# Hybrid layer with S5, forgetting-attention and HGRN branches, gated and merged

A Trainium2 kernel in Tile, and a series of changes to it. Each change is traced through the code, then its result is given.

The kernel normalizes `x`, transposes it into `hT_hi` and `hT_lo`, and computes every projection as three matmuls over high and low parts (`mm3`), some of them through Strassen products. The S5, forgetting-attention and HGRN branches are Python generators, and letter strings such as `"fssfssfs"` decide how their steps are interleaved when the instructions are emitted. TensorE accumulates into the PSUM pools `ps` and `sm`, four slots each, and ScalarE and VectorE evacuate them; weights stream in on the sync queue, through `wp` and, for the Strassen products, `sw`, and results needed later are parked in DRAM by `keep`. SBUF is shared through tags with few buffers (`h0`, `h1`, `s0`, `s1`) and through pools opened and closed as stacks on a left and a right side. Data dependencies between tiles, slot reuse within a tag and a few `tc.keep_in_program_order` calls order the engines.

## The inputs

The reference program's inputs, by name, type and shape:

~~~text
x: float32 [1, 512, 2048]
norm_g: float32 [1, 2048]
w_in: float32 [1, 2048, 16392]
b_gate: float32 [1, 6144]
fox_bf: float32 [1, 8]
hg_lb: float32 [1, 1024]
hg_norm_g: float32 [1, 1024]
s5_a_re: float32 [1, 64, 64]
s5_a_im: float32 [1, 64, 64]
s5_log_dt: float32 [1, 64]
s5_b_re: float32 [1, 64, 64, 16]
s5_b_im: float32 [1, 64, 64, 16]
s5_c_re: float32 [1, 64, 16, 64]
s5_c_im: float32 [1, 64, 16, 64]
s5_d: float32 [1, 1024]
s5_w_glu: float32 [1, 1024, 2048]
w_br_a: float32 [1, 1024, 2048]
w_br_b: float32 [1, 1024, 2048]
w_br_c: float32 [1, 1024, 2048]
w_out: float32 [1, 2048, 2048]
final_g: float32 [2048]
~~~

## The kernel

This version passes the check below. Parts that the changes do not touch are left out, as marked.

~~~python
import math
from contextlib import ExitStack
import concourse.bass as bass
import concourse.tile as tile
from concourse import mybir
from concourse._compat import with_exitstack
F32 = mybir.dt.float32
F32R = mybir.dt.float32r
BF16 = mybir.dt.bfloat16
I32 = mybir.dt.int32
U8 = mybir.dt.uint8
AF = mybir.ActivationFunctionType
ALU = mybir.AluOpType
MULT, ADD, SUB, MAX, MIN = ALU.mult, ALU.add, ALU.subtract, ALU.max, ALU.min
P = 128
T = 512
NT = T // P
D = 2048
KD = D // P
W = 1024
KW = W // P
H = 8
EPS = 1e-6
CHUNK = 64
NCH = T // CHUNK
K2, T2 = KD // 2, T // 2
LEVELS = (1, 2, 4, 8, 16, 32, 64)
NPAIR = 32
QP = 4
NQ = NPAIR // QP
L = 4
NC = T // L
AHEAD = 200
NEG = -1.0e30
MAGIC = 12582912.0
# ... lines 36 to 41 left out
PI_CLAMP = 3.1415925
GELU_S = math.sqrt(2.0 / math.pi)
@with_exitstack
def hybrid_kernel(ctx: ExitStack, tc: tile.TileContext, a: dict, out: bass.AP, dbg=None):
    nc = tc.nc
    V, S, G, TE = nc.vector, nc.scalar, nc.gpsimd, nc.tensor
    tt, ts, stt = V.tensor_tensor, V.tensor_scalar, V.scalar_tensor_tensor
    const = ctx.enter_context(tc.tile_pool(name="const", bufs=1))
    wp = ctx.enter_context(tc.tile_pool(name="wp", bufs=2))
    ps = ctx.enter_context(tc.tile_pool(name="ps", bufs=4, space=bass.MemoryType.PSUM))
    sm = ctx.enter_context(tc.tile_pool(name="sm", bufs=4, space=bass.MemoryType.PSUM))
    def acc(name):
        return ps.tile([P, 512], F32, tag="acc", name=name)
    def small(name):
        return sm.tile([P, 512], F32, tag="small", name=name)
    def load_const(key, shape, dt=F32, pool=const):
        t = pool.tile(shape, dt, name=key + "_t")
        nc.gpsimd.dma_start(t, a[key])
        return t
    early = {}
    def split(src, hi, lo):
        S.copy(hi, src)
        tt(lo, src, hi.bitcast(F32), SUB)
    def stream(key, g, k0, nk, n, dst=None):
        if (key, g, k0) in early:
            return early.pop((key, g, k0))
        with tc.high_priority(offset=AHEAD):
            raw = wp.tile([P, nk, n], F32, tag="wraw", name="wraw", bufs=3)
            nc.sync.dma_start(raw, a[key][g][:, k0 * n:(k0 + nk) * n].rearrange("p (k n) -> p k n", k=nk))
            if dst is None:
                hi = wp.tile([P, nk, n], F32R, tag="whi", name="whi", bufs=2)
                lo = wp.tile([P, nk, n], F32R, tag="wlo", name="wlo", bufs=2)
# ... lines 74 to 76 left out
        return hi, lo
    def mm3(o, wh, wl, mh, ml, first, last, swap=False):
        if swap:
            wh, wl, mh, ml = mh, ml, wh, wl
        for i, (l_, r_) in enumerate(((wh, mh), (wh, ml), (wl, mh))):
            TE.matmul(o, l_, r_, start=first and i == 0, stop=last and i == 2)
    def proj_cm(key, g, nk_all, mh, ml, mk=acc, n=256, order=None):
        step = 1024 // n
        outs = [mk(f"{key}{g}_{c}") for c in range(n // P)]
        order = order or range(0, nk_all, step)
        for k0 in order:
            hi, lo = stream(key, g, k0, step, n)
            for c, o in enumerate(outs):
                cs = slice(c * P, (c + 1) * P)
                for k in range(step):
                    mm3(o, hi[:, k, cs], lo[:, k, cs], mh(k0 + k), ml(k0 + k),
                        k0 == order[0] and k == 0, k0 == order[-1] and k == step - 1)
        return outs
    def proj_tm(key, g, nk_all, sh, sl, n, mk=acc, step=4):
        outs = [mk(f"{key}{g}_{t}") for t in range(NT)]
        for k0 in range(0, nk_all, step):
            hi, lo = stream(key, g, k0, step, n)
            for t, o in enumerate(outs):
                for k in range(step):
                    mm3(o[:, :n], hi[:, k, :], lo[:, k, :], sh(k0 + k, t), sl(k0 + k, t),
                        k0 + k == 0, k0 + k == nk_all - 1, swap=True)
        return outs
    def rsqrt(pool, o, x, n):
        r = pool.tile([P, n], F32, tag="rsq_r", name="rsq_r")
        t = pool.tile([P, n], F32, tag="rsq_t", name="rsq_t")
        S.activation(r, x, AF.Ln)
        S.activation(r, r, AF.Exp, scale=-0.5)
        tt(t, r, r, MULT)
        tt(t, t, x, MULT)
        ts(t, t, -0.5, 1.5, MULT, ADD)
        tt(o, r, t, MULT)
    def cmul(o_r, o_i, a_r, a_i, b_r, b_i, t1, t2):
        tt(t1, a_r, b_r, MULT)
        tt(t2, a_i, b_i, MULT)
        tt(o_r, t1, t2, SUB)
        tt(t1, a_r, b_i, MULT)
        tt(t2, a_i, b_r, MULT)
        tt(o_i, t1, t2, ADD)
    def use_ln_exp():
        tc.keep_in_program_order(S.preload_act_table_set("natural_log_exp_and_others"))
    ident = const.tile([P, P], F32, name="ident")
    nc.scalar.dma_start(ident, a["c_ident"])
    ones = const.tile([P, P], F32, name="ones")
    V.memset(ones, 1.0)
    use_ln_exp()
    L_, R_ = "left", "right"
    def pool(name, side):
        cm = tc.tile_pool(name=name, bufs=1, side=side)
        return cm.__enter__(), lambda: cm.__exit__(None, None, None)
    par = const.tile([P, 3, NPAIR], F32, name="par")
    nc.scalar.dma_start(par, a["s5_par"])
    dcol = const.tile([32, NPAIR], F32, name="dcol")
    nc.scalar.dma_start(dcol, a["s5_dskip"])
    bg = const.tile([P, 3, KD], F32, name="bg")
    hp = ctx.enter_context(tc.tile_pool(name="hp", bufs=1))
    dp = ctx.enter_context(tc.tile_pool(name="dp", bufs=1, space=bass.MemoryType.DRAM))
    hT_hi = hp.tile([P, KD, T], F32R, tag="h0", name="hT_hi")
    hT_lo = hp.tile([P, KD, T], F32R, tag="h1", name="hT_lo")
    tf, end_tf = pool("tf", R_)
    T_hi = [tf.tile([P, K2, T2], F32R, name=f"T_hi{i}") for i in range(4)]
    T_lo = [tf.tile([P, K2, T2], F32R, name=f"T_lo{i}") for i in range(4)]
    xp, end_xp = pool("xp", R_)
    ng = const.tile([P, KD], F32, name="ng")
    xs = xp.tile([P, NT, D], F32, name="xs")
    with tc.high_priority():
        for t in range(NT):
            nc.sync.dma_start(xs[:, t], a["x"][t * P:(t + 1) * P, :])
    nc.scalar.dma_start(ng, a["norm_g"])
    for t in range(NT):
        sq = T_lo[t].rearrange("p k t -> p (k t)")
        ss = xp.tile([P, 1], F32, name="ss", bufs=NT)
        rs = xp.tile([P, 1], F32, name="rs", bufs=NT)
        S.activation(sq, xs[:, t], AF.Square, accum_out=ss)
        ts(ss, ss, 1.0 / D, EPS, MULT, ADD)
        rsqrt(xp, rs, ss, 1)
        for q in range(4):
            sl = slice(q * 512, (q + 1) * 512)
            last = ts(xs[:, t, sl], xs[:, t, sl], rs, None, MULT)
    tc.keep_in_program_order(last)
    for k in (0, K2):
        raw = wp.tile([P, 4, 256], F32, tag="wraw", name="wraw", bufs=3)
        tc.keep_in_program_order(nc.sync.dma_start(
            raw, a["w_sg"][0][:, k * 256:(k + 4) * 256].rearrange("p (k n) -> p k n", k=4)))
        hi = wp.tile([P, 4, 256], F32R, tag="whi", name="whi", bufs=2)
        lo = wp.tile([P, 4, 256], F32R, tag="wlo", name="wlo", bufs=2)
        tc.keep_in_program_order(S.copy(hi, raw))
        tc.keep_in_program_order(tt(lo, raw, hi.bitcast(F32), SUB))
        early["w_sg", 0, k] = hi, lo
    def b_half(k, l):
        return xs[:, 2 * l:2 * l + 2, k * P:(k + 1) * P]
    for k in [k0 + d for k0 in (0, 4) for d in (*range(4), *range(K2, K2 + 4))]:
        pt = small("pt")
        for t in range(NT):
            TE.transpose(pt[:, t * P:(t + 1) * P], xs[:, t, k * P:(k + 1) * P], ident)
        hi = S.activation(hT_hi[:, k], pt, AF.Copy, scale=ng[:, k:k + 1])
        lo = stt(hT_lo[:, k], pt, ng[:, k:k + 1], hT_hi[:, k].bitcast(F32), MULT, SUB)
        if k == 0:
            tc.keep_in_program_order(hi)
            tc.keep_in_program_order(lo)
        S.activation(xs[:, :, k * P:(k + 1) * P], pt.rearrange("p (t n) -> p t n", t=NT), AF.Copy,
                     scale=ng[:, k:k + 1])
    def h_sums():
        tp = lambda v: v.rearrange("p (l n) -> p l n", l=2)
        for k in range(K2):
            b11, b12, b21, b22 = (b_half(k + K2 * j, l) for j in range(2) for l in range(2))
            t1, t2, t3, t4 = ts_ = [xp.tile([P, T2], F32, name=f"t{i}") for i in range(4)]
            for o, x, y in ((t1, b12, b11), (t3, b22, b12), (t2, b22, tp(t1)), (t4, tp(t2), b21)):
                G.tensor_tensor(tp(o), x, y, SUB)
            for i, t_ in enumerate(ts_):
                S.copy(T_hi[i][:, k], t_)
                tt(T_lo[i][:, k], t_, T_hi[i][:, k].bitcast(F32), SUB)
    nc.scalar.dma_start(bg, a["b_gate"])
    def hh(k):
        return hT_hi[:, k, :]
    def hl(k):
        return hT_lo[:, k, :]
    def hth(k, t):
        return hT_hi[:, k, t * P:(t + 1) * P]
    def htl(k, t):
        return hT_lo[:, k, t * P:(t + 1) * P]
    kept = {}
    def keep(key, g, t_):
        d = kept[key, g] = dp.tile([P, 2, T], F32, name=f"keep_{key}{g}")
        nc.scalar.dma_start(d.rearrange("p i t -> p (i t)"), t_)
    def fetch(pl, key, g, i=None, tag="kept", bufs=2):
        with tc.high_priority(offset=AHEAD):
            t_ = pl.tile([P, 2, T] if i is None else [P, T], F32, tag=tag, name=tag, bufs=bufs)
            nc.gpsimd.dma_start(t_, kept[key, g] if i is None else kept[key, g][:, i])
        return t_
    def silu2(key, g, z, o):
        for c in range(2):
            th = gw.tile([P, T], F32, name="th")
            S.activation(th, z[c], AF.Tanh, scale=0.5)
            stt(o[:, c], th, 1.0, z[c], ADD, MULT)
        keep(key, g, o.rearrange("p c t -> p (c t)"))
    def gate(n, g, z):
        for c in range(2):
            d = 2 * g + c
            S.activation(z[:, c], z[:, c], AF.Tanh, scale=0.5, bias=bg[:, "abc".index(n), d:d + 1])
        keep("mg" + n, g, z.rearrange("p c t -> p (c t)"))
    gw, end_gw = pool("gw", L_)
    for g in range(3):
        z = gw.tile([P, 2, T], F32, tag="z", name="z", bufs=2)
        silu2("sg", g, proj_cm("w_sg", g, KD, hh, hl, order=(0, 8, 4, 12)), z)
        if g == 0:
            h_sums()
    end_xp()
    ts(bg, bg, 0.5, None, MULT)
    sw, end_sw = pool("sw", R_)
    count = {"form": 0, "prod": 0}
    def strassen(key, g, n=256, slots=False):
        def bh(j, l):
            ks, tl_ = slice(j * K2, (j + 1) * K2), slice(l * T2, (l + 1) * T2)
            return hT_hi[:, ks, tl_], hT_lo[:, ks, tl_]
        a_ = {}
        gt = G.tensor_tensor
        def raw(i, j):
            if j not in a_:
                a_[j] = t_ = sw.tile([P, K2 * 256], F32, name="raw", bufs=3)
                if n == 256:
                    nc.sync.dma_start(t_, a[key][g][:, j * K2 * 256:(j + 1) * K2 * 256])
                    t_ = t_.rearrange("p (k i n) -> p i k n", i=2, n=P)
                else:
                    t_ = t_.rearrange("p (i k n) -> p i k n", i=2, n=P)
                    for b in range(2):
                        nc.sync.dma_start(t_[:, b], a[key][2 * g + b][:, j * K2 * P:(j + 1) * K2 * P]
                                          .rearrange("p (k n) -> p k n", n=P))
                a_[j] = t_
            return a_[j][:, i]
        def sum_(n, x, y, op, o=None):
            a_[n] = wp.tile([P, K2, P], F32, tag="wraw", name=n, bufs=3) if o is None else o
            gt(a_[n], x, y, op)
        def form(n):
# ... lines 255 to 265 left out
            hi = pl.tile([P, K2, P], F32R, tag="whi", name="whi", bufs=nb)
            lo = pl.tile([P, K2, P], F32R, tag="wlo", name="wlo", bufs=nb)
            split(src, hi, lo)
            return hi, lo
        def prod(n, b):
            with tc.high_priority(offset=AHEAD):
                hi, lo = form(n)
            count["prod"] += 1
            o = (acc if count["prod"] % 2 else small)("r")[:, :T2]
            for k in range(K2):
                mm3(o, hi[:, k], lo[:, k], b[0][:, k], b[1][:, k], k == 0, k == K2 - 1)
            return o
        def tf_(i):
            return T_hi[i], T_lo[i]
        def half(nm):
            return sw.tile([P, T2], F32, tag=nm, name=nm)
        p1, u2, u3 = half("p1"), half("u2"), half("u3")
        o = gw.tile([P, 2, T], F32, tag="z", name="z", bufs=2)
        def end(i, l, x, y, op):
            if slots:
                d = o[:, i].rearrange("p (t c) -> p c t", t=L)[:, l * (NC // 2):(l + 1) * (NC // 2)]
                x, y = (v.rearrange("p (c t) -> p c t", t=L) for v in (x, y))
            else:
                d = o[:, i, l * T2:(l + 1) * T2]
            tt(d, x, y, op)
# ... lines 291 to 316 left out
    def s5_gen(sp, y_s):
        N = NPAIR
        def tl(nm, shape=None, **kw):
            return sp.tile(shape or [P, N], F32, name=nm, **kw)
        Z = [tl(f"Z{i}", [P, QP, L, 2, 16]) for i in range(2)]
        CA = [tl(f"CA{i}", [P, QP, L + 1, 2, 16]) for i in range(2)]
        TZ = tl("TZ", [P, QP, L, 32])
        EX = [tl(f"EX{i}", [P, QP, NC + 1]) for i in range(2)]
# ... lines 325 to 328 left out
        k_ = sp.tile([P, N], I32, name="k_")
# ... lines 330 to 385 left out
        NU = 7
        u_r, u_i = tl("u_r", [P, NU, N]), tl("u_i", [P, NU, N])
        w_r, w_i, v_r, v_i = tl("w_r"), tl("w_i"), tl("v_r"), tl("v_i")
        def unit(o_r, o_i, x_r, x_i):
            tt(t1, x_r, x_r, MULT)
            tt(t2, x_i, x_i, MULT)
            tt(t1, t1, t2, ADD)
            ts(t1, t1, -0.5, 1.5, MULT, ADD)
            tt(o_r, x_r, t1, MULT)
            tt(o_i, x_i, t1, MULT)
# ... lines 396 to 403 left out
        def su(q):
            U = tl("U", [P, QP, NC], bufs=2)
            z = kept["su", q // 2][:, q % 2].rearrange("(j r) (t c) -> t r j c", j=QP, t=L)
            for t in range(L):
                nc.gpsimd.dma_start(U[32 * (L - 1 - t):32 * (L - t)], z[t])
            return U
        def out_(q, ga):
            pt = small("s5yt")
            for t in range(L):
                TE.transpose(pt[:, t * P:(t + 1) * P], ga[:, t * P:(t + 1) * P], ident)
            S.activation(y_s[:, q].rearrange("p (c t) -> p t c", t=L),
                         pt.rearrange("p (t c) -> p t c", t=L), AF.Copy, scale=0.5)
        TA, TB = tl("TA", [P, QP, NC]), tl("TB", [P, QP, NC])
        def tables(q):
# ... lines 418 to 446 left out
            PH = [tl(f"PH{i}", [P, QP, NC]) for i in range(2)]
# ... lines 448 to 461 left out
        def matrices(q):
            js = slice(q * QP, (q + 1) * QP)
            VIN = [tl(f"VIN{i}", [P, QP, P]) for i in range(2)]
# ... lines 465 to 481 left out
            for s in range(1, L):
                S.copy(TZ[32 * (L - 1 - s):32 * (L - s), :, s:L, :], TZ[96:, :, 0:L - s, :])
            return VIN
        U_next = su(0)
        for q in range(NQ + 1):
            if q < NQ:
                PH, R4 = tables(q)
                yield
            if q > 0:
                out_(q - 1, ga)
            if q == NQ:
                return
            VIN = matrices(q)
            yield
            U, U_next = U_next, su(q + 1) if q + 1 < NQ else None
            pv = [small("s5pv"), small("s5pv")]
            for i in range(2):
                for j in range(QP):
                    TE.matmul(pv[i][:, j * P:(j + 1) * P], VIN[i][:, j], U[:, j], start=True, stop=True)
            vr, vi = (p.rearrange("p (j n) -> p j n", j=QP) for p in pv)
            WV = [tl(f"WV{i}", [P, QP, NC]) for i in range(2)]
            tt(TA, PH[0], vr, MULT)
            tt(TB, PH[1], vi, MULT)
            tt(WV[0], TA, TB, ADD)
            tt(TA, PH[0], vi, MULT)
            tt(TB, PH[1], vr, MULT)
            tt(WV[1], TA, TB, SUB)
            r4f = R4.rearrange("p j n -> p (j n)")
            for i in range(2):
                wf = WV[i].rearrange("p j n -> p (j n)")
                V.tensor_tensor_scan(wf, r4f, wf, 0.0, MULT, ADD)
            cmul(EX[0][:, :, 1:], EX[1][:, :, 1:], PH[0], PH[1], WV[0], WV[1], TA, TB)
            yield
            py = small("s5py")
            for j in range(QP):
                o = py.rearrange("p (t j c) -> p j t c", t=L, j=QP)[:, j]
                TE.matmul(o, U[:, j], TZ[:, j].rearrange("p s c -> p (s c)"), start=True, stop=False)
                for i in range(2):
                    TE.matmul(o, EX[i][:, j, 0:NC], CA[i][:, j, 1:].rearrange("p s g c -> p (s g c)"),
                              start=False, stop=i == 1)
            ga = tl("ga", [P, QP * NC])
            S.activation(ga, py, AF.Square)
            ts(ga, ga, 0.044715, 1.0, MULT, ADD)
            tt(ga, ga, py, MULT)
            S.activation(ga, ga, AF.Tanh, scale=GELU_S)
            stt(ga, ga, 1.0, py, ADD, MULT)
            yield
    def fox_gen(fp, c_s):
        tri = load_const("c_tri", [P, P], pool=fp)
        cmask = load_const("c_cmask", [P, P], pool=fp)
        cmask_bf = fp.tile([P, P], BF16, name="cmask_bf")
        ident_bf = fp.tile([P, P], BF16, name="ident_bf")
        V.tensor_copy(cmask_bf, cmask)
        V.tensor_copy(ident_bf, ident)
        bf = fp.tile([P, H], F32, name="bf")
        nc.gpsimd.dma_start(bf, a["fox_bf"].partition_broadcast(P))
        scale = float(P) ** -0.5
        def values(p):
            v_ps = proj_tm("w_fv", p, KD, hth, htl, 258)
            v_s = fp.tile([P, NT, 256], F32, name="v_s", bufs=2)
            fx = fp.tile([P, NT, 2], F32, name="fx")
# ... lines 543 to 545 left out
            ls, z, z2, pl = (fp.tile([P, NT, 2], F32, name=n, bufs=2) for n in ("ls", "lz", "lz2", "lp"))
            stt(z, fx, -1.0, fx, MULT, MIN)
            S.activation(z, z, AF.Exp)
            ts(z2, z, 2.0, None, ADD)
            V.reciprocal(z2, z2)
            tt(z, z, z2, MULT)
            tt(z2, z, z, MULT)
            ts(pl, z2, 1.0 / 17, None, MULT)
            for c in (15, 13, 11, 9, 7, 5, 3):
                stt(pl, pl, 1.0 / c, z2, ADD, MULT)
            stt(pl, pl, 1.0, z, ADD, MULT)
            ts(ls, fx, 0.0, None, MIN)
            stt(ls, pl, -2.0, ls, MULT, ADD)
            lsp = fp.tile([P, NT, 2], F32, name="lsp", bufs=2)
            V.memset(lsp[:, 0], 0.0)
# ... lines 561 to 563 left out
            return v_s, ls, lsp
        def queries(h):
            q_ps, = proj_cm("w_fq", h, KD, hh, hl, n=P)
            q_s = fp.tile([P, T], F32, name="q_s", bufs=2)
            S.activation(q_s, q_ps, AF.Copy, scale=scale)
            return q_s
        def keys(h):
            k_ps, = proj_cm("w_fk", h, KD, hh, hl, n=P)
            k_s = fp.tile([P, T], F32, name="k_s", bufs=2)
            S.copy(k_s, k_ps)
            return k_s
        nv = values(0)
        yield
        nq = queries(0)
        yield
        nk = keys(0)
        yield
        for h in range(H):
            i = h % 2
            q_s, k_s = nq, nk
            gs = fetch(fp, "fg", h // 2, i)
            if i == 0:
                v_s, ls, lsp = nv
# ... lines 587 to 589 left out
                ct = fp.tile([P, NT, 2], F32, name="ct")
                V.tensor_copy(ct, pc[:, 0:8].rearrange("p (t h) -> p t h", h=2))
            dg = fp.tile([P, NT, P], F32, name="dg")
# ... lines 593 to 595 left out
            pr = [fp.tile([P, (t + 1) * P], F32, name=f"pr{t}") for t in range(NT)]
            mx = fp.tile([P, NT], F32, name="mx")
            sums = fp.tile([P, NT], F32, name="sums")
# ... lines 599 to 613 left out
            if h + 1 < H:
# ... lines 615 to 619 left out
                nq = queries(h + 1)
                yield
            PT = [fp.tile([P, T - j * P], F32, name=f"PT{j}") for j in range(NT)]
            for j in range(NT):
                pt = small("pt2")
                for t in range(j, NT):
                    TE.transpose(pt[:, t * P:(t + 1) * P], pr[t][:, j * P:(j + 1) * P], ident)
                S.copy(PT[j], pt[:, j * P:])
            yield
            if h + 1 < H:
                nk = keys(h + 1)
                yield
            po = small("po")
            for j in range(NT):
                TE.matmul(po[:, j * P:], v_s[:, j, i * P:(i + 1) * P], PT[j], start=j == 0, stop=j == NT - 1)
            stt(c_s[:, h], po, 0.5, gs, MULT, MULT)
            yield
    def hgrn_gen(gp, a_s):
        reset = load_const("c_reset", [P, T], pool=gp)
        lm = gp.tile([P, len(LEVELS), P], U8, name="lm")
        for n0 in (0, 4):
            n = min(4, len(LEVELS) - n0)
            lmf = gp.tile([P, T], F32, tag="X", name="lmf", bufs=3)
            nc.gpsimd.dma_start(lmf[:, :n * P], a["c_levels"][:, n0 * P:(n0 + n) * P])
            V.tensor_copy(lm[:, n0:n0 + n], lmf[:, :n * P].rearrange("p (n s) -> p n s", s=P))
        lb_in = load_const("hg_lb", [P, H], pool=gp)
        hng = load_const("hg_norm_g", [P, H], pool=gp)
        lb, tmp, a_lb, l1m, dlm = (gp.tile([P, H], F32, name=n) for n in ("lb", "lbt", "a_lb", "l1m", "dlm"))
        use_ln_exp()
        tt(tmp, lb_in, lb_in, SUB)
        S.activation(tmp, tmp, AF.Exp)
        V.reciprocal(lb, tmp)
        tt(tmp, tmp, lb, MULT)
        tt(lb, tmp, tmp, SUB)
        ts(a_lb, lb, 2.0 ** -64, None, MAX)
        S.activation(a_lb, a_lb, AF.Ln)
        ts(tmp, lb, 0.0, NEG, ALU.is_le, MULT)
        tt(a_lb, a_lb, tmp, ADD)
        S.activation(l1m, lb, AF.Ln, scale=-1.0, bias=1.0)
        tt(dlm, l1m, a_lb, SUB)
        def t5(nm, **kw):
            return gp.tile([P, T], F32, tag=nm, name=nm, **kw)
        def decays(h):
            hc = slice(h, h + 1)
            z = fetch(gp, "hf", h // 2, h % 2, tag="z")
            e, ls, k = t5("e"), t5("ls"), t5("k", bufs=2)
            S.activation(e, z, AF.Abs)
            S.activation(e, e, AF.Exp, scale=-1.0)
            S.activation(e, e, AF.Ln, bias=1.0)
            stt(ls, z, 0.0, e, MIN, SUB)
            tt(k, ls, z, SUB)
            S.activation(k, k, AF.Exp, bias=l1m[:, hc])
            S.activation(e, ls, AF.Abs, bias=dlm[:, hc])
            S.activation(e, e, AF.Exp, scale=-1.0)
            S.activation(e, e, AF.Ln, bias=1.0)
            ts(ls, ls, l1m[:, hc], a_lb[:, hc], ADD, MAX)
            tt(ls, ls, e, ADD)
            F = t5("F", bufs=2)
            V.tensor_tensor_scan(F, reset, ls, 0.0, MULT, ADD)
            return k, F
        ts(hng, hng, 0.5, None, MULT)
        def queries(h):
            return fetch(gp, "hq", h // 2, h % 2, tag="q")
        def gates(h):
            return fetch(gp, "hg", h // 2, h % 2, tag="gs")
        nxt = decays(0), queries(0), gates(0)
        for h in range(H):
            i = h % 2
            hc = slice(h, h + 1)
            (k, F), q, gs = nxt
            v_s = v_s if i else fetch(gp, "hi", h // 2, tag="hv_s").rearrange("p i t -> p (i t)").rearrange("p (t n) -> p t n", t=NT)
            more = h + 1 < H
            if more:
                kF = decays(h + 1)
            ST = gp.tile([P, NT, P], F32, name="ST", bufs=2)
            pd = small("hpd")
            for t in range(NT):
                sl = slice(t * P, (t + 1) * P)
                TE.matmul(pd[:, sl], k[:, sl], q[:, sl], start=True, stop=True)
            tt(ST, pd.rearrange("p (t s) -> p t s", t=NT),
               ident.unsqueeze(1).to_broadcast([P, NT, P]), MULT)
            def level(n, X):
                pl = small("hpl")
                for t in range(NT):
                    sl = slice(t * P, (t + 1) * P)
                    TE.matmul(pl[:, sl], X[:, sl], X[:, sl], start=True, stop=True)
                V.copy_predicated(ST, lm[:, n, :].unsqueeze(1).to_broadcast([P, NT, P]),
                                  pl.rearrange("p (t s) -> p t s", t=NT))
            for n, b in enumerate(LEVELS[:-1]):
                nb = T // (2 * b)
                X, E = t5("X", bufs=3), t5("E", bufs=2)
                v = lambda t_: t_.rearrange("p (n h b) -> p n h b", h=2, b=b)
                Fv, Xv, Ev = v(F), v(X), v(E)
                mid = Fv[:, :, 0, b - 1:b].to_broadcast([P, nb, b])
                tt(Ev[:, :, 0], mid, Fv[:, :, 0], SUB)
                tt(Ev[:, :, 1], Fv[:, :, 1], mid, SUB)
                S.activation(E, E, AF.Exp)
                tt(Xv[:, :, 0], Ev[:, :, 0], v(k)[:, :, 0], MULT)
                tt(Xv[:, :, 1], Ev[:, :, 1], v(q)[:, :, 1], MULT)
                level(n, X)
                if n == 2:
                    if more:
                        q_ = queries(h + 1)
                    yield
            if more:
                g_ = gates(h + 1)
            yield
            c3 = lambda t_: t_.rearrange("p (c s) -> p c s", s=CHUNK)
            F3 = c3(F)
            eL = gp.tile([P, NCH, 1], F32, name="eL")
            S.activation(eL, F3[:, :, CHUNK - 1:], AF.Exp)
            Kd, Qd, X = t5("X", bufs=3), t5("X", bufs=3), t5("E", bufs=2)
            tt(c3(Kd), F3[:, :, CHUNK - 1:].to_broadcast([P, NCH, CHUNK]), F3, SUB)
            S.activation(Kd, Kd, AF.Exp)
            S.activation(Qd, F, AF.Exp)
            tt(Kd, Kd, k, MULT)
            tt(Qd, Qd, q, MULT)
            v = lambda t_: t_.rearrange("p (n h s) -> p n h s", h=2, s=CHUNK)
            V.tensor_copy(v(X)[:, :, 0], v(Kd)[:, :, 0])
            V.tensor_copy(v(X)[:, :, 1], v(Qd)[:, :, 1])
            level(len(LEVELS) - 1, X)
            K3, Q3 = c3(Kd), c3(Qd)
            for c, o in ((0, 1), (4, 5)):
                ts(K3[:, c], K3[:, c], eL[:, o], None, MULT)
            for c, o in ((3, 2), (7, 6)):
                ts(Q3[:, c], Q3[:, c], eL[:, o], None, MULT)
            po = small("hpo")
            for j in (0, 2):
                TE.matmul(po[:, j * P:(j + 1) * P], Kd[:, j * P:(j + 1) * P],
                          Qd[:, (j + 1) * P:(j + 2) * P], start=True, stop=True)
            S1 = gp.tile([P, 2, P], F32, name="S1")
            S.copy(S1, po.rearrange("p (n h s) -> p n h s", h=2, s=P)[:, :, 0])
            ee = gp.tile([P, 2, 1], F32, name="ee")
            tt(ee[:, 0], eL[:, 2], eL[:, 3], MULT)
            tt(ee[:, 1], eL[:, 4], eL[:, 5], MULT)
            KQ = t5("X", bufs=3)
            K2, Q2 = KQ[:, 0:256], KQ[:, 256:512]
            ts(K2[:, 0:P], Kd[:, 0:P], ee[:, 0], None, MULT)
            ts(K2[:, P:P + 64], Kd[:, P:P + 64], eL[:, 3], None, MULT)
            V.tensor_copy(K2[:, P + 64:], Kd[:, P + 64:256])
            V.tensor_copy(Q2[:, 0:64], Qd[:, 256:320])
            ts(Q2[:, 64:P], Qd[:, 320:384], eL[:, 4], None, MULT)
# ... lines 762 to 765 left out
            S2 = gp.tile([P, 2, 2, P], F32, name="S2")
            S.copy(S2, p2.rearrange("p (j i s) -> p j i s", j=2, i=2))
            def blk(s_, t):
                if t == s_:
                    return ST[:, t]
                if t == s_ + 1 and s_ != 1:
                    return S1[:, s_ // 2]
                return S2[:, s_, t - 2]
# ... lines 774 to 778 left out
            if more:
                nxt = kF, q_, g_
            sq, o_s = t5("E", bufs=2), t5("E", bufs=2)
            ss = gp.tile([P, NT], F32, name="oss")
            rs = gp.tile([P, NT], F32, name="ors")
            for t in range(NT):
                sl = slice(t * P, (t + 1) * P)
                S.activation(sq[:, sl], pout[:, sl], AF.Square, accum_out=ss[:, t:t + 1])
            ts(ss, ss, 1.0 / P, EPS, MULT, ADD)
            rsqrt(gp, rs, ss, NT)
            tt(o_s.rearrange("p (t s) -> p t s", t=NT), pout.rearrange("p (t s) -> p t s", t=NT),
               rs.unsqueeze(2).to_broadcast([P, NT, P]), MULT)
            yield
            pt = small("hpt")
            for t in range(NT):
                sl = slice(t * P, (t + 1) * P)
                TE.transpose(pt[:, sl], o_s[:, sl], ident)
            stt(a_s[:, h], pt, hng[:, hc], gs, MULT, MULT)
    cy, end_cy = pool("cy", L_)
    c_s = cy.tile([P, KW, T], F32, tag="s0", name="c_s")
    y_s = cy.tile([P, KW, T], F32, tag="s1", name="y_s")
    def hgrn_values(p):
        v_ps = proj_tm("w_hi", p, KD, hth, htl, 256)
        v_s = wp.tile([P, NT, 256], F32, tag="wraw", name="hv", bufs=3)
        for t in range(NT):
            S.copy(v_s[:, t], v_ps[t][:, 0:256])
        keep("hi", p, v_s.rearrange("p t n -> p (t n)"))
    fp, end_fp = pool("fox", R_)
    sp, end_sp = pool("s5", L_)
    s5, fox = s5_gen(sp, y_s), fox_gen(fp, c_s)
    for o in "fssfssfs" + "fsffsffsfs" * (H - 1):
        next(s5 if o == "s" else fox, None)
    for _ in s5:
        pass
    end_sp()
    def split_branch(o, src, ks=range(KW)):
        for k in ks:
            split(src[:, k], o[0][:, k], o[1][:, k])
        return lambda k: o[0][:, k], lambda k: o[1][:, k]
    def pair(tag, nm):
        t_ = hp.tile([P, 2, KW, T], F32R, tag=tag, name=nm)
        return t_[:, 0], t_[:, 1]
    def merge(pl, mer, key, bh, bl, first=False):
        for g in range(KD // 2):
            th = fetch(pl, "mg" + key, g)
            b_ps = proj_cm("w_br" + key, g, KW, bh, bl)
            for c in range(2):
                d = 2 * g + c
                stt(mer[:, d] if first else th[:, c], th[:, c], 1.0, b_ps[c], ADD, MULT)
                if not first:
                    tt(mer[:, d], th[:, c], mer[:, d], ADD)
            yield
    later = {}
    def glu_and_merges(pl):
        yh, yl = split_branch(pair("h1", "y_hl"), y_s)
        b_s = cy.tile([P, KW, T], F32, tag="s1", name="b_s")
        for g in range(KW // 2):
            p2 = fetch(pl, "sg", g)
            z1 = proj_cm("w_glu1", g, KW, yh, yl)
            yield
            z2 = proj_cm("w_glu2", g, KW, yh, yl)
            for c in range(2):
                th = pl.tile([P, T], F32, tag="th", name="th", bufs=2)
                S.activation(th, z2[c], AF.Tanh, scale=0.5)
                stt(th, th, 1.0, z1[c], ADD, MULT)
                stt(b_s[:, 2 * g + c], th, 0.25, p2[:, c], MULT, MULT)
            yield
        branch = pair("h0", "cb_hl")
        ch, cl = split_branch(branch, c_s)
        later["mer"] = mer = hp.tile([P, KD, T], F32, tag="h1", name="mer")
        yield from merge(pl, mer, "c", ch, cl, first=True)
        bh, bl = split_branch(branch, b_s)
        later["a"] = [cy.tile([P, KW, T], F32R, tag=f"s{i}", name=f"a_hl{i}") for i in range(2)]
        yield from merge(pl, mer, "b", bh, bl)
    kp, end_kp = pool("kp", L_)
    rest = glu_and_merges(kp)
    for o in "rfrfrf":
        next(fox if o == "f" else rest)
    end_fp()
    gp, end_gp = pool("hg", R_)
    a_s = gp.tile([P, KW, T], F32, name="a_s")
    hgrn = hgrn_gen(gp, a_s)
    done = 0
    for h in range(H):
        for o in "grgrgr" if h % 2 else "grgrg":
            next(hgrn if o == "g" else rest, None)
        if "a" in later:
            split_branch(later["a"], a_s, range(done, h))
            done = h
    next(rest, None)
    next(hgrn, None)
    ah, al = split_branch(later["a"], a_s, range(done, H))
    end_gp()
    for _ in rest:
        pass
    mer = later["mer"]
    for _ in merge(kp, mer, "a", ah, al):
        pass
    end_kp()
    end_cy()
    lp, end_lp = pool("lp", R_)
    m_lo = lp.tile([P, KD, T], F32R, name="m_lo")
    m_hi = hp.tile([P, KD, T], F32R, tag="h0", name="m_hi")
    for k in range(KD):
        split(mer[:, k], m_hi[:, k], m_lo[:, k])
    op, end_op = pool("op", R_)
    fg = op.tile([P, D], F32, name="fg")
    nc.gpsimd.dma_start(fg, a["final_g"].partition_broadcast(P))
    xo = [op.tile([P, D], F32, name=f"xo{t}") for t in range(NT)]
    for t in range(NT):
        nc.gpsimd.dma_start(xo[t], a["x"][t * P:(t + 1) * P, :])
    use_ln_exp()
    mh = lambda k, t: m_hi[:, k, t * P:(t + 1) * P]
    ml = lambda k, t: m_lo[:, k, t * P:(t + 1) * P]
    NG = D // 512
    ss = [op.tile([P, NG], F32, name=f"ss{t}") for t in range(NT)]
    def finish(t, g, o_ps):
        sl = slice(g * 512, (g + 1) * 512)
        sq = op.tile([P, 512], F32, name="sq", bufs=2)
        stt(xo[t][:, sl], o_ps, 0.5, xo[t][:, sl], MULT, ADD)
        S.activation(sq, xo[t][:, sl], AF.Square, accum_out=ss[t][:, g:g + 1])
        tt(xo[t][:, sl], xo[t][:, sl], fg[:, sl], MULT)
    for g in range(NG - 1):
        o_ps = proj_tm("w_out", g, KD, mh, ml, 512, step=2, mk=acc if g % 2 else small)
# ... lines 903 to 905 left out
    wl_hi = hp.tile([P, KD, 512], F32R, tag="h1", name="wl_hi")
    wl_lo = wl.tile([P, KD, 512], F32R, name="wl_lo")
    for k in range(0, KD, 2):
        stream("w_out", NG - 1, k, 2, 512, dst=(wl_hi[:, k:k + 2], wl_lo[:, k:k + 2]))
    for t in range(NT):
# ... lines 911 to 914 left out
        s1 = op.tile([P, 1], F32, name="s1", bufs=2)
        rs = op.tile([P, 1], F32, name="rs", bufs=2)
# ... lines 917 to 930 left out
_COLS = {}
# ... lines 932 to 937 left out
def _layout(inp):
    import numpy as np
    def f(n):
        return np.asarray(inp[n])
    def blocks(w, n):
        k, m = w.shape
        return np.ascontiguousarray(w.reshape(k // P, P, m // n, n).transpose(2, 1, 0, 3).reshape(m // n, P, -1))
    w_in = f("w_in")[0]
    def cols(n):
        o, w = _COLS[n]
        return w_in[:, o:o + w]
# ... lines 949 to 968 left out
    r["w_out"] = blocks(f("w_out")[0], 512)
    def gp(v):
        return v.reshape(NPAIR, 2, 64).transpose(1, 2, 0).reshape(P, NPAIR)
    ld = np.broadcast_to(f("s5_log_dt")[0][:, None], (64, 64))
# ... lines 973 to 986 left out
def kernel(**inputs):
# ... lines 988 to 992 left out
    args = {k[3:]: nc.dram_tensor(k, v.shape, mybir.dt.from_np(v.dtype), kind="ExternalInput").ap()
            for k, v in arrays.items()}
    out = nc.dram_tensor("out_0", (T, D), F32, kind="ExternalOutput").ap()
# ... lines 996 to 1000 left out
~~~

## The check

Each version is built for the chip and then run in the instruction-level simulator with its race detector on. The run must end, and the outputs must be finite and agree with the reference within bounds. A version can fail by a data race (a PSUM bank conflict among them), a semaphore race, a deadlock, NaN or inf, wrong values, a read of memory that it has not written, or a refusal by the build. The simulator fills memory that was never written with NaN and refuses most reads of bytes that still belong to an earlier tile. Tile gives a tile its slot at its first write; tiles of one tag take their slots in the order in which the code first writes them, while other ready work may be reordered; a deadlock over slots is found when the kernel is built.

## Change 1, to the kernel above

~~~diff
--- before.py
+++ after.py
@@ -794,6 +794,7 @@
                 sl = slice(t * P, (t + 1) * P)
                 TE.transpose(pt[:, sl], o_s[:, sl], ident)
             stt(a_s[:, h], pt, hng[:, hc], gs, MULT, MULT)
+            yield
     cy, end_cy = pool("cy", L_)
     c_s = cy.tile([P, KW, T], F32, tag="s0", name="c_s")
     y_s = cy.tile([P, KW, T], F32, tag="s1", name="y_s")
@@ -803,22 +804,21 @@
         for t in range(NT):
             S.copy(v_s[:, t], v_ps[t][:, 0:256])
         keep("hi", p, v_s.rearrange("p t n -> p (t n)"))
-    fp, end_fp = pool("fox", R_)
-    sp, end_sp = pool("s5", L_)
+    fp, end_fp = pool("fox", L_)
+    sp, end_sp = pool("s5", R_)
     s5, fox = s5_gen(sp, y_s), fox_gen(fp, c_s)
     for o in "fssfssfs" + "fsffsffsfs" * (H - 1):
         next(s5 if o == "s" else fox, None)
     for _ in s5:
         pass
     end_sp()
-    def split_branch(o, src, ks=range(KW)):
-        for k in ks:
-            split(src[:, k], o[0][:, k], o[1][:, k])
-        return lambda k: o[0][:, k], lambda k: o[1][:, k]
-    def pair(tag, nm):
-        t_ = hp.tile([P, 2, KW, T], F32R, tag=tag, name=nm)
-        return t_[:, 0], t_[:, 1]
-    def merge(pl, mer, key, bh, bl, first=False):
+    def split_branch(o, src):
+        for k in range(KW):
+            split(src[:, k], o[:, 0, k], o[:, 1, k])
+        return lambda k: o[:, 0, k], lambda k: o[:, 1, k]
+    def branch():
+        return hp.tile([P, 2, KW, T], F32R, tag="h0", name="branch")
+    def merge(pl, key, bh, bl, first=False):
         for g in range(KD // 2):
             th = fetch(pl, "mg" + key, g)
             b_ps = proj_cm("w_br" + key, g, KW, bh, bl)
@@ -828,9 +828,8 @@
                 if not first:
                     tt(mer[:, d], th[:, c], mer[:, d], ADD)
             yield
-    later = {}
     def glu_and_merges(pl):
-        yh, yl = split_branch(pair("h1", "y_hl"), y_s)
+        yh, yl = split_branch(branch(), y_s)
         b_s = cy.tile([P, KW, T], F32, tag="s1", name="b_s")
         for g in range(KW // 2):
             p2 = fetch(pl, "sg", g)
@@ -843,41 +842,34 @@
                 stt(th, th, 1.0, z1[c], ADD, MULT)
                 stt(b_s[:, 2 * g + c], th, 0.25, p2[:, c], MULT, MULT)
             yield
-        branch = pair("h0", "cb_hl")
-        ch, cl = split_branch(branch, c_s)
-        later["mer"] = mer = hp.tile([P, KD, T], F32, tag="h1", name="mer")
-        yield from merge(pl, mer, "c", ch, cl, first=True)
-        bh, bl = split_branch(branch, b_s)
-        later["a"] = [cy.tile([P, KW, T], F32R, tag=f"s{i}", name=f"a_hl{i}") for i in range(2)]
-        yield from merge(pl, mer, "b", bh, bl)
-    kp, end_kp = pool("kp", L_)
+        yield from merge(pl, "c", *split_branch(branch(), c_s), first=True)
+        yield from merge(pl, "b", *split_branch(branch(), b_s))
+    mer = hp.tile([P, KD, T], F32, tag="h1", name="mer")
+    ap, end_ap = pool("ap", R_)
+    a_s = ap.tile([P, KW, T], F32, name="a_s")
+    kp, end_kp = pool("kp", R_)
     rest = glu_and_merges(kp)
     for o in "rfrfrf":
         next(fox if o == "f" else rest)
     end_fp()
     gp, end_gp = pool("hg", R_)
-    a_s = gp.tile([P, KW, T], F32, name="a_s")
     hgrn = hgrn_gen(gp, a_s)
-    done = 0
-    for h in range(H):
-        for o in "grgrgr" if h % 2 else "grgrg":
-            next(hgrn if o == "g" else rest, None)
-        if "a" in later:
-            split_branch(later["a"], a_s, range(done, h))
-            done = h
-    next(rest, None)
-    next(hgrn, None)
-    ah, al = split_branch(later["a"], a_s, range(done, H))
+    for o in "grgrgr" * H:
+        next(hgrn if o == "g" else rest, None)
+    for _ in hgrn:
+        pass
     end_gp()
     for _ in rest:
         pass
-    mer = later["mer"]
-    for _ in merge(kp, mer, "a", ah, al):
-        pass
     end_kp()
     end_cy()
-    lp, end_lp = pool("lp", R_)
+    lp, end_lp = pool("lp", L_)
     m_lo = lp.tile([P, KD, T], F32R, name="m_lo")
+    br, end_br = pool("br", R_)
+    for _ in merge(br, "a", *split_branch(br.tile([P, 2, KW, T], F32R, name="branch_a"), a_s)):
+        pass
+    end_br()
+    end_ap()
     m_hi = hp.tile([P, KD, T], F32R, tag="h0", name="m_hi")
     for k in range(KD):
         split(mer[:, k], m_hi[:, k], m_lo[:, k])
~~~

The change swaps the sides of several pools, moves every `branch` tile but the last to tag `h0`, allocates `mer` and `a_s` earlier, and yields after each `hgrn_gen` head. Two things are to be checked: whether each tile of tags `h0` and `h1` has had its last read before its successor's first write, and whether the pools fit and close in stack order on each side.

Tag `h0` now holds `hT_hi`, three `branch` tiles and `m_hi`; `h1` holds `hT_lo`, `mer` and `wl_hi`. `fox` gets 3 + 7 x 6 = 45 steps before `rest` starts; its last projection, `keys(7)`, belongs to head 6, and head 7 skips both `if h + 1 < H` blocks. The kernel above, which passes, takes the slot of `hT_lo` in `h1` in its first `rest` step after the same 45 steps, so no projection of `fox` comes later. `rest` splits `y_s` in its first step, `c_s` after eight GLU steps, and `b_s` after the eight groups of merge "c", each past its predecessor's last matmul. `m_hi` follows the drain of `rest`; `mer` is first written in merge "c", and `wl_hi` only after `m_hi` and `m_lo` have been split from `mer`.

Left holds `cy` and `fox`, right `s5`, later `ap`, `kp`, `hg`; `lp` replaces `cy`, `br` sits on `ap`, and every close that is printed takes the top of its side. While `fox` lives, `a_s` (16 KiB) and `kp` (12) take less than `s5` did: `Z`, `CA`, `TZ`, `EX`, `U`, `PH`, `VIN` and `WV` alone need 31. In the `hg` phase the sum is unchanged. In merge "a", `hp` 64, `wp` 28, `lp` 32, `ap` 16 and `br` 40 make about 180 KiB, of the roughly 208 KiB per partition that the Trainium skill's page "SBUF — State Buffer" leaves usable. `for _ in hgrn` completes `a_s` beforehand.

Verdict: it passes the check.

Result: the version passed the check.

## Change 2, to the kernel above

~~~diff
--- before.py
+++ after.py
@@ -499,7 +499,7 @@
                 for j in range(QP):
                     TE.matmul(pv[i][:, j * P:(j + 1) * P], VIN[i][:, j], U[:, j], start=True, stop=True)
             vr, vi = (p.rearrange("p (j n) -> p j n", j=QP) for p in pv)
-            WV = [tl(f"WV{i}", [P, QP, NC]) for i in range(2)]
+            WV = [tl(f"WV{i}", [P, QP, NC], tag=f"WV{i}") for i in range(2)]
             tt(TA, PH[0], vr, MULT)
             tt(TB, PH[1], vi, MULT)
             tt(WV[0], TA, TB, ADD)
@@ -519,7 +519,7 @@
                 for i in range(2):
                     TE.matmul(o, EX[i][:, j, 0:NC], CA[i][:, j, 1:].rearrange("p s g c -> p (s g c)"),
                               start=False, stop=i == 1)
-            ga = tl("ga", [P, QP * NC])
+            ga = tl("ga", [P, QP * NC], tag="WV0")
             S.activation(ga, py, AF.Square)
             ts(ga, ga, 0.044715, 1.0, MULT, ADD)
             tt(ga, ga, py, MULT)
@@ -564,7 +564,7 @@
             return v_s, ls, lsp
         def queries(h):
             q_ps, = proj_cm("w_fq", h, KD, hh, hl, n=P)
-            q_s = fp.tile([P, T], F32, name="q_s", bufs=2)
+            q_s = fp.tile([P, T], F32, name="q_s")
             S.activation(q_s, q_ps, AF.Copy, scale=scale)
             return q_s
         def keys(h):
~~~

The change puts `ga` under the tag `WV0`, which it now shares with `WV[0]`, and gives `q_s` one buffer in place of two. Two things are to be checked: whether every read of `q_s` for head `h` is emitted before `queries(h + 1)` writes the next one, and whether `out_(q - 1, ga)` has read `ga` before the next `WV[0]` is written.

`queries(h + 1)` is called inside head `h`, and its `S.activation(q_s, q_ps, ...)` is the first write of the next `q_s`. From that call to the end of the head every line is printed: the `PT` transposes read `pr`, `keys(h + 1)` reads `k_ps`, the `po` matmuls read `v_s` and `PT`, and `stt(c_s[:, h], ...)` reads `po` and `gs`. None names `q_s`, and the next head starts by rebinding it to `nq`. Every read of the old tile is thus emitted before the new write, and one slot only makes that write wait for those reads.

Under `WV0` the writes run `WV[0]`, `ga`, `WV[0]`, `ga`, each 512 fp32 per partition. The last reader of `WV[0]` is `cmul` into `EX`, emitted before the `yield` ahead of `py`, while `ga` is first written from `py`. The last reader of `ga` is `out_(q - 1, ga)`, emitted before `matrices(q)` and so before `tt(WV[0], TA, TB, ADD)`. Each wait points to earlier work, and no value is overwritten early.

Verdict: it passes the check.

Result: the version passed the check.

## Change 3, to the kernel above

~~~diff
--- before.py
+++ after.py
@@ -147,11 +147,16 @@
         for t in range(NT):
             nc.sync.dma_start(xs[:, t], a["x"][t * P:(t + 1) * P, :])
     nc.scalar.dma_start(ng, a["norm_g"])
+    sums = [xp.tile([P, 1], F32, name=f"ss{t}") for t in range(NT)]
+    def square(t):
+        tc.keep_in_program_order(
+            S.activation(T_lo[t].rearrange("p k t -> p (k t)"), xs[:, t], AF.Square, accum_out=sums[t]))
+    square(0)
     for t in range(NT):
-        sq = T_lo[t].rearrange("p k t -> p (k t)")
-        ss = xp.tile([P, 1], F32, name="ss", bufs=NT)
+        if t + 1 < NT:
+            square(t + 1)
+        ss = sums[t]
         rs = xp.tile([P, 1], F32, name="rs", bufs=NT)
-        S.activation(sq, xs[:, t], AF.Square, accum_out=ss)
         ts(ss, ss, 1.0 / D, EPS, MULT, ADD)
         rsqrt(xp, rs, ss, 1)
         for q in range(4):
~~~

The change gives each row tile its own sum tile and issues each Square one iteration ahead through `square`, kept in program order. Two things are to be checked: whether `square(t + 1)` reads `xs[:, t + 1]` before the in-place scaling by `rs` reaches it, and whether the order imposed by `tc.keep_in_program_order` agrees with the dependencies among the squares, `last` and the loads of `xs`.

Iteration `t` emits `square(t + 1)` and then four `ts` instructions that scale only `xs[:, t, sl]`. Row `t + 1` is scaled in iteration `t + 1`, and row 0 is squared by `square(0)` ahead of the loop. For each row the emitted order is therefore load, Square, scaling, and the scaling waits for the Square because both touch the same bytes. The Square outputs go to four separate `T_lo[t]` tiles of 8 x 256 = 2048 elements, which equals `D`, and the sums to four separate `[P, 1]` tiles. An early Square overwrites neither the scratch nor the sum of another row.

The kept instructions here are, as emitted, `square(0)` to `square(3)`, then `last`, then the early `w_sg` loads with their splits. A Square needs only its row's load, emitted earlier and not itself kept; it reads nothing that `rsqrt`, a scaling or another Square produces. `last` needs `rs` of row 3, which comes from `square(3)`, already ahead of it. Every edge points backwards, so the fixed order closes no cycle.

Verdict: it passes the check.

Result: the version passed the check.

## Change 4, on top of change 3

~~~diff
--- before.py
+++ after.py
@@ -191,11 +191,10 @@
             b11, b12, b21, b22 = (b_half(k + K2 * j, l) for j in range(2) for l in range(2))
             t1, t2, t3, t4 = ts_ = [xp.tile([P, T2], F32, name=f"t{i}") for i in range(4)]
             for o, x, y in ((t1, b12, b11), (t3, b22, b12), (t2, b22, tp(t1)), (t4, tp(t2), b21)):
-                G.tensor_tensor(tp(o), x, y, SUB)
+                tt(tp(o), x, y, SUB)
             for i, t_ in enumerate(ts_):
                 S.copy(T_hi[i][:, k], t_)
                 tt(T_lo[i][:, k], t_, T_hi[i][:, k].bitcast(F32), SUB)
-    nc.scalar.dma_start(bg, a["b_gate"])
     def hh(k):
         return hT_hi[:, k, :]
     def hl(k):
@@ -641,12 +640,18 @@
             yield
     def hgrn_gen(gp, a_s):
         reset = load_const("c_reset", [P, T], pool=gp)
-        lm = gp.tile([P, len(LEVELS), P], U8, name="lm")
+        half = lambda t_: (t_[..., 0:CHUNK], t_[..., CHUNK:P])
+        id64 = gp.tile([P, CHUNK], F32, name="id64")
+        tt(id64, *half(ident), ADD)
+        lm = gp.tile([P, len(LEVELS) - 1, CHUNK], U8, name="lm")
         for n0 in (0, 4):
-            n = min(4, len(LEVELS) - n0)
+            n = min(4, len(LEVELS) - 1 - n0)
             lmf = gp.tile([P, T], F32, tag="X", name="lmf", bufs=3)
             nc.gpsimd.dma_start(lmf[:, :n * P], a["c_levels"][:, n0 * P:(n0 + n) * P])
-            V.tensor_copy(lm[:, n0:n0 + n], lmf[:, :n * P].rearrange("p (n s) -> p n s", s=P))
+            tt(lm[:, n0:n0 + n], *half(lmf[:, :n * P].rearrange("p (n s) -> p n s", s=P)), ADD)
+        STs = [gp.tile([P, NT, P], F32, name=f"STf{i}") for i in range(2)]
+        for st in STs:
+            G.memset(st[CHUNK:, :, 0:CHUNK], 0.0)
         lb_in = load_const("hg_lb", [P, H], pool=gp)
         hng = load_const("hg_norm_g", [P, H], pool=gp)
         lb, tmp, a_lb, l1m, dlm = (gp.tile([P, H], F32, name=n) for n in ("lb", "lbt", "a_lb", "l1m", "dlm"))
@@ -696,20 +701,18 @@
             more = h + 1 < H
             if more:
                 kF = decays(h + 1)
-            ST = gp.tile([P, NT, P], F32, name="ST", bufs=2)
-            pd = small("hpd")
-            for t in range(NT):
-                sl = slice(t * P, (t + 1) * P)
-                TE.matmul(pd[:, sl], k[:, sl], q[:, sl], start=True, stop=True)
-            tt(ST, pd.rearrange("p (t s) -> p t s", t=NT),
-               ident.unsqueeze(1).to_broadcast([P, NT, P]), MULT)
+            SC = gp.tile([P, NT, CHUNK], F32, name="SC")
+            def chunks(nm, x, y):
+                o = small(nm)[:, 0:NT * CHUNK]
+                for t in range(NT):
+                    for c in range(2):
+                        sl = slice((2 * t + c) * CHUNK, (2 * t + c + 1) * CHUNK)
+                        TE.matmul(o[c * CHUNK:(c + 1) * CHUNK, t * CHUNK:(t + 1) * CHUNK], x[:, sl], y[:, sl],
+                                  start=True, stop=True)
+                return o.rearrange("p (t s) -> p t s", t=NT)
+            tt(SC, chunks("hpd", k, q), id64.unsqueeze(1).to_broadcast([P, NT, CHUNK]), MULT)
             def level(n, X):
-                pl = small("hpl")
-                for t in range(NT):
-                    sl = slice(t * P, (t + 1) * P)
-                    TE.matmul(pl[:, sl], X[:, sl], X[:, sl], start=True, stop=True)
-                V.copy_predicated(ST, lm[:, n, :].unsqueeze(1).to_broadcast([P, NT, P]),
-                                  pl.rearrange("p (t s) -> p t s", t=NT))
+                V.copy_predicated(SC, lm[:, n, :].unsqueeze(1).to_broadcast([P, NT, CHUNK]), chunks("hpl", X, X))
             for n, b in enumerate(LEVELS[:-1]):
                 nb = T // (2 * b)
                 X, E = t5("X", bufs=3), t5("E", bufs=2)
@@ -733,16 +736,20 @@
             F3 = c3(F)
             eL = gp.tile([P, NCH, 1], F32, name="eL")
             S.activation(eL, F3[:, :, CHUNK - 1:], AF.Exp)
-            Kd, Qd, X = t5("X", bufs=3), t5("X", bufs=3), t5("E", bufs=2)
+            Kd, Qd = t5("X", bufs=3), t5("X", bufs=3)
             tt(c3(Kd), F3[:, :, CHUNK - 1:].to_broadcast([P, NCH, CHUNK]), F3, SUB)
             S.activation(Kd, Kd, AF.Exp)
             S.activation(Qd, F, AF.Exp)
             tt(Kd, Kd, k, MULT)
             tt(Qd, Qd, q, MULT)
-            v = lambda t_: t_.rearrange("p (n h s) -> p n h s", h=2, s=CHUNK)
-            V.tensor_copy(v(X)[:, :, 0], v(Kd)[:, :, 0])
-            V.tensor_copy(v(X)[:, :, 1], v(Qd)[:, :, 1])
-            level(len(LEVELS) - 1, X)
+            p6 = small("hpl")[:, 0:NT * CHUNK]
+            for t in range(NT):
+                TE.matmul(p6[0:CHUNK, t * CHUNK:(t + 1) * CHUNK], c3(Kd)[:, 2 * t], c3(Qd)[:, 2 * t + 1],
+                          start=True, stop=True)
+            ST = STs[i]
+            S.copy(ST[0:CHUNK, :, CHUNK:P], p6[0:CHUNK].rearrange("p (t s) -> p t s", t=NT))
+            S.copy(ST[0:CHUNK, :, 0:CHUNK], SC[0:CHUNK])
+            S.copy(ST[CHUNK:, :, CHUNK:P], SC[CHUNK:])
             K3, Q3 = c3(Kd), c3(Qd)
             for c, o in ((0, 1), (4, 5)):
                 ts(K3[:, c], K3[:, c], eL[:, o], None, MULT)
@@ -835,6 +842,7 @@
             yield
     later = {}
     def glu_and_merges(pl):
+        use_ln_exp()
         yh, yl = split_branch(pair("h1", "y_hl"), y_s)
         b_s = cy.tile([P, KW, T], F32, tag="s1", name="b_s")
         for g in range(KW // 2):
@@ -844,9 +852,13 @@
             z2 = proj_cm("w_glu2", g, KW, yh, yl)
             for c in range(2):
                 th = pl.tile([P, T], F32, tag="th", name="th", bufs=2)
-                S.activation(th, z2[c], AF.Tanh, scale=0.5)
-                stt(th, th, 1.0, z1[c], ADD, MULT)
-                stt(b_s[:, 2 * g + c], th, 0.25, p2[:, c], MULT, MULT)
+                S.activation(th, z2[c], AF.Abs)
+                S.activation(th, th, AF.Exp, scale=-1.0)
+                S.activation(th, th, AF.Ln, bias=1.0)
+                stt(th, z2[c], 0.0, th, MIN, SUB)
+                S.activation(th, th, AF.Exp)
+                tt(th, th, z1[c], MULT)
+                stt(b_s[:, 2 * g + c], th, 0.5, p2[:, c], MULT, MULT)
             yield
         branch = pair("h0", "cb_hl")
         ch, cl = split_branch(branch, c_s)
~~~

The change packs the HGRN levels into 64-column `SC` blocks copied into persistent `STs`, moves `h_sums` to VectorE, drops the `b_gate` load, and rewrites the GLU sigmoid with Exp and Ln. Two things are to be checked: whether `bg` is written before `ts(bg, bg, 0.5, None, MULT)` reads it, and whether every quadrant of `ST` that `blk` exposes holds the right values for each head.

`bg` comes from `const.tile([P, 3, KD], F32, name="bg")`, which writes nothing, and the deleted `nc.scalar.dma_start(bg, a["b_gate"])` was what filled it in the version it starts from. The code from the tile to `end_xp()` then names `bg` only in `gate`, which the loop over three `silu2` groups does not call. `ts(bg, bg, 0.5, None, MULT)` is the first instruction on the tile and reads 48 columns per partition that have no writer.

`STs[i]` gets its lower-left quadrant once, from `G.memset(st[CHUNK:, :, 0:CHUNK], 0.0)`. Every head copies `SC` into the two diagonal quadrants and `p6` into the upper right. `p6` multiplies chunk `2 * t` of `Kd` with chunk `2 * t + 1` of `Qd` before the in-place scalings of `K3` and `Q3`, so `blk` sees four right quadrants. The GLU chain leaves sigmoid times `z1` times 0.5 times `p2`, the old product. These parts hold, but the multiply on `bg` precedes the HGRN and GLU work and reads unwritten memory.

Verdict: it reads memory that it has not written, or goes out of bounds.

Result: the version read memory that it had not written, or went out of bounds.

~~~text
RuntimeError: Attempt to read data for sbuf tensor bg_76 (id: 10) accessed memory that's uninitialized
~~~

## Change 5, to the kernel above

~~~diff
--- before.py
+++ after.py
@@ -806,7 +806,7 @@
     fp, end_fp = pool("fox", R_)
     sp, end_sp = pool("s5", L_)
     s5, fox = s5_gen(sp, y_s), fox_gen(fp, c_s)
-    for o in "fssfssfs" + "fsffsffsfs" * (H - 1):
+    for o in "fssfssfs" + "fsffsffsfs" * 4 + "fsffsffsfss" * (H - 5):
         next(s5 if o == "s" else fox, None)
     for _ in s5:
         pass
@@ -830,6 +830,7 @@
             yield
     later = {}
     def glu_and_merges(pl):
+        use_ln_exp()
         yh, yl = split_branch(pair("h1", "y_hl"), y_s)
         b_s = cy.tile([P, KW, T], F32, tag="s1", name="b_s")
         for g in range(KW // 2):
@@ -839,9 +840,13 @@
             z2 = proj_cm("w_glu2", g, KW, yh, yl)
             for c in range(2):
                 th = pl.tile([P, T], F32, tag="th", name="th", bufs=2)
-                S.activation(th, z2[c], AF.Tanh, scale=0.5)
-                stt(th, th, 1.0, z1[c], ADD, MULT)
-                stt(b_s[:, 2 * g + c], th, 0.25, p2[:, c], MULT, MULT)
+                S.activation(th, z2[c], AF.Abs)
+                S.activation(th, th, AF.Exp, scale=-1.0)
+                S.activation(th, th, AF.Ln, bias=1.0)
+                stt(th, z2[c], 0.0, th, MIN, SUB)
+                S.activation(th, th, AF.Exp)
+                tt(th, th, z1[c], MULT)
+                stt(b_s[:, 2 * g + c], th, 0.5, p2[:, c], MULT, MULT)
             yield
         branch = pair("h0", "cb_hl")
         ch, cl = split_branch(branch, c_s)
~~~

The change adds an `s` step to each of the last three rounds of the s5/fox schedule and computes the GLU sigmoid with Abs, Exp and Ln instead of Tanh. Two things are to be checked: whether the extra `next(s5, None)` calls keep the `small` slots and shared tiles in a workable order, and whether the new `th` chain leaves the same product in `b_s`.

Each of the last three rounds is `"fsffsffsfss"`, six `f` and five `s`, so `fox` keeps its 45 steps and only `s5` advances sooner. The added `s` stands directly behind an existing one, with no `f` between. Within `s5`, both `pv` tiles, `py` and `s5yt` are written and read by their last consumer before the next `yield`, so in the printed lines these steps leave no `small` slot open. `ga` crosses a `yield` but is touched by `s5` alone. An extra call either emits a step that a later `s` or `for _ in s5` would emit or, once the generator is exhausted, returns `None`. All of `y_s` is still emitted before `end_sp()` and the first `rest` step.

The new chain forms `exp(-|z2|)`, then `ln(1 + e)`, then `min(z2, 0)` minus that, which is the log of the sigmoid. `e` lies in 0 to 1, so nothing overflows. The Trainium skill's page "ScalarE: Activation LUTs" puts exp and ln in `natural_log_exp_and_others` and abs in every set, so the preload that `use_ln_exp()` adds covers the chain. The last Exp gives the sigmoid, multiplied by `z1`, 0.5 and `p2`. The old form, `(tanh(z2 / 2) + 1) * 0.25`, equals 0.5 times the sigmoid, so `b_s` holds the same product.

Verdict: it passes the check.

Result: the version passed the check.
